# A change to a kernel

A Trainium2 kernel in Tile. Each change is traced through the code before it is run; then its result is given, and at the end why.

## The inputs

From the reference program:

~~~python
D_MODEL = 1024
BATCH = 1
SEQ = 2048
DEPTH = 1
HG_HEADS = 4
HG_KDIM = 128
HG_VDIM = 128
HG_WIDTH = HG_HEADS * HG_KDIM
CHUNK = 32
LRU_WIDTH = 512
LRU_BLOCKS = 8
LRU_BLOCK_DIM = LRU_WIDTH // LRU_BLOCKS
CONV_WIDTH = 4
LRU_C = 8.0
D_MIX = HG_WIDTH + LRU_WIDTH
D_IN = 4 * HG_WIDTH + 2 * LRU_WIDTH
D_FF = -(-8 * D_MODEL // (3 * 256)) * 256
EPS = 1e-6
kernel_name = 'hybrid_hgrn2_rglru_parallel_heads'
_drawn_inputs = setup_inputs
def setup_inputs(seed: int = 0) -> dict:
    key = jax.random.key(seed)
    ks = jax.random.split(key, 20)
    f32 = jnp.float32
    nrm = lambda k, shape, scale: (jax.random.normal(k, shape, f32) * scale)
    s_lru = jax.random.uniform(ks[12], (DEPTH, LRU_WIDTH), f32, 0.9, 0.999) ** (1.0 / LRU_C)
    return {
        'x': nrm(ks[0], (BATCH, SEQ, D_MODEL), 1.0),
        'mix_norm_w': 1.0 + nrm(ks[1], (DEPTH, D_MODEL), 0.02),
        'w_in': nrm(ks[2], (DEPTH, D_MODEL, D_IN), D_MODEL ** -0.5),
        'hg_lb': nrm(ks[3], (DEPTH + 1, HG_WIDTH), 0.5),
        'hg_norm_w': 1.0 + nrm(ks[4], (DEPTH, HG_VDIM), 0.02),
        'conv_w': nrm(ks[5], (DEPTH, CONV_WIDTH, LRU_WIDTH), CONV_WIDTH ** -0.5),
        'conv_b': nrm(ks[6], (DEPTH, LRU_WIDTH), 0.02),
        'lru_wa': nrm(ks[7], (DEPTH, LRU_BLOCKS, LRU_BLOCK_DIM, LRU_BLOCK_DIM), LRU_BLOCK_DIM ** -0.5),
        'lru_ba': nrm(ks[8], (DEPTH, LRU_WIDTH), 0.02),
        'lru_wx': nrm(ks[9], (DEPTH, LRU_BLOCKS, LRU_BLOCK_DIM, LRU_BLOCK_DIM), LRU_BLOCK_DIM ** -0.5),
        'lru_bx': nrm(ks[10], (DEPTH, LRU_WIDTH), 0.02),
        'lru_a': jnp.log(s_lru) - jnp.log1p(-s_lru),
        'w_out': nrm(ks[11], (DEPTH, D_MIX, D_MODEL), D_MIX ** -0.5),
        'ffn_norm_w': 1.0 + nrm(ks[13], (DEPTH, D_MODEL), 0.02),
        'w_gate_up': nrm(ks[14], (DEPTH, D_MODEL, 2 * D_FF), D_MODEL ** -0.5),
        'w_down': nrm(ks[15], (DEPTH, D_FF, D_MODEL), D_FF ** -0.5),
        'final_norm_w': 1.0 + nrm(ks[16], (D_MODEL,), 0.02),
    }
def setup_inputs(seed=0):
    import zlib
    import numpy as np
    out = dict(_drawn_inputs(seed))
    spreads = {}
    factors = {'mix_norm_w': 3.557,
     'hg_norm_w': 6.789,
     'lru_ba': 29.469,
     'lru_bx': 26.912,
     'ffn_norm_w': 11.897,
     'final_norm_w': 8.159,
     'conv_b': 3.298}
    for name, (base, spread) in spreads.items():
        noise = np.random.default_rng([zlib.crc32(name.encode()), seed]).standard_normal(out[name].shape)
        drawn = base * np.exp(spread * noise) if base else spread * noise
        out[name] = __import__('jax').numpy.asarray(drawn.astype(out[name].dtype))
    for name, factor in factors.items():
        out[name] = (out[name] * factor).astype(out[name].dtype)
    return out
~~~

## The kernel

This version passes the check below.

~~~python
from contextlib import ExitStack
import concourse.bass as bass
import concourse.tile as tile
from concourse import mybir
from concourse._compat import with_exitstack
from concourse.masks import make_identity
F32 = mybir.dt.float32
F32R = mybir.dt.float32r
AF = mybir.ActivationFunctionType
ALU = mybir.AluOpType
P = 128
SEQ = 2048
D = 1024
KT = D // P
HEADS = 4
NU = 4
DFF = 2816
NF = DFF // P
EPS = 1e-6
T = 1024
CW = 512
NC = T // CW
TPC = CW // P
NTT = T // P
SUB = 32
FG = 2
C_LB0, C_LB1, C_CONVW, C_CONVB, C_BA, C_BX, C_A, C_NW, C_HN = 0, 4, 8, 24, 28, 32, 36, 40, 48
N_COLS = 49
@with_exitstack
def hybrid_layer(ctx: ExitStack, tc: tile.TileContext, x, x_t, norm_w, cols, w_in, gate_w, w_out, w_gu, w_down, out):
    nc = tc.nc
    const = ctx.enter_context(tc.tile_pool(name="const", bufs=1))
    sb = ctx.enter_context(tc.tile_pool(name="sb", bufs=1))
    small = ctx.enter_context(tc.tile_pool(name="small", bufs=2))
    psp = ctx.enter_context(tc.tile_pool(name="ps", bufs=4, space=bass.MemoryType.PSUM))
    def f(t):
        return t.bitcast(F32)
    def page(nm, dt=F32):
        return sb.tile([P, CW], dt, tag="pg", name=nm, bufs=16)
    def late(nm):
        return sb.tile([P, CW], F32, tag="late", name=nm, bufs=6)
    def bank(nm):
        return psp.tile([P, CW], F32, tag="mm", name=nm)
    def aux(nm):
        return psp.tile([P, CW], F32, tag="aux", name=nm)
    ident = const.tile([P, P], F32, name="ident")
    make_identity(nc, ident)
    mask = const.tile([P, CW], mybir.dt.bfloat16, name="mask")
    nc.gpsimd.memset(mask, 1.0)
    nc.gpsimd.memset(mask.rearrange("p (n s) -> p n s", s=SUB)[:, :, 0:1], 0.0)
    sc_t = []
    for i in range(2):
        s = const.tile([P, TPC, P], F32, name=f"sct{i}")
        nc.gpsimd.memset(s, 0.0)
        sc_t.append(s)
    carry = const.tile([P, 2, HEADS, P], F32, name="carry")
    nc.gpsimd.memset(carry[:, 0], 0.0)
    hist = const.tile([P, NU, 3], F32, name="hist")
    nc.gpsimd.memset(hist, 0.0)
    hst = const.tile([P, NU], F32, name="hst")
    nc.gpsimd.memset(hst, 0.0)
    par = const.tile([P, N_COLS], F32, name="par")
    nc.sync.dma_start(out=par, in_=cols)
    ones = const.tile([P, 1], F32, name="ones")
    nc.gpsimd.memset(ones, 1.0)
    graw = sb.tile([P, D], F32, tag="raw", name="graw", bufs=2)
    nc.sync.dma_start(out=graw, in_=gate_w)
    gwh = const.tile([P, D], F32R, name="gwh")
    gwl = const.tile([P, D], F32R, name="gwl")
    nc.scalar.copy(out=gwh, in_=graw)
    nc.vector.tensor_tensor(out=gwl, in0=graw, in1=f(gwh), op=ALU.subtract)
    tinies = const.tile([P, 17, 4], F32, name="tinies")
    n4 = [0]
    def tiny():
        n4[0] += 1
        return tinies[:, n4[0] - 1, :]
    v = nc.vector
    mhalf = tiny()
    nc.gpsimd.memset(mhalf, -0.5)
    l0, l1 = par[:, C_LB0 : C_LB0 + 4], par[:, C_LB1 : C_LB1 + 4]
    lmax, le0, le1, lsum, lb, omlb, nomlb = (tiny() for _ in range(7))
    v.tensor_tensor(out=lmax, in0=l0, in1=l1, op=ALU.max)
    v.tensor_tensor(out=le0, in0=l0, in1=lmax, op=ALU.subtract)
    v.tensor_tensor(out=le1, in0=l1, in1=lmax, op=ALU.subtract)
    nc.scalar.activation(out=le0, in_=le0, func=AF.Exp)
    nc.scalar.activation(out=le1, in_=le1, func=AF.Exp)
    v.tensor_tensor(out=lsum, in0=le0, in1=le1, op=ALU.add)
    v.reciprocal(out=lsum, in_=lsum)
    v.tensor_tensor(out=lb, in0=le0, in1=lsum, op=ALU.mult)
    v.tensor_scalar(out=omlb, in0=lb, scalar1=-1.0, scalar2=1.0, op0=ALU.mult, op1=ALU.add)
    v.tensor_scalar(out=nomlb, in0=omlb, scalar1=-1.0, scalar2=None, op0=ALU.mult)
    za = par[:, C_A : C_A + 4]
    zabs, ze, zs, zs2, zp, zr, msp, nmsp = (tiny() for _ in range(8))
    v.tensor_scalar(out=zr, in0=za, scalar1=-1.0, scalar2=None, op0=ALU.mult)
    v.tensor_tensor(out=zabs, in0=za, in1=zr, op=ALU.max)
    nc.scalar.activation(out=ze, in_=zabs, func=AF.Exp, scale=-1.0)
    v.tensor_scalar(out=zr, in0=ze, scalar1=2.0, scalar2=None, op0=ALU.add)
    v.reciprocal(out=zr, in_=zr)
    v.tensor_tensor(out=zs, in0=ze, in1=zr, op=ALU.mult)
    v.tensor_tensor(out=zs2, in0=zs, in1=zs, op=ALU.mult)
    v.tensor_scalar(out=zp, in0=zs2, scalar1=1.0 / 15.0, scalar2=None, op0=ALU.mult)
    for c in (13.0, 11.0, 9.0, 7.0, 5.0, 3.0):
        v.scalar_tensor_tensor(out=zp, in0=zp, scalar=1.0 / c, in1=zs2, op0=ALU.add, op1=ALU.mult)
    v.scalar_tensor_tensor(out=zp, in0=zp, scalar=1.0, in1=zs, op0=ALU.add, op1=ALU.mult)
    v.tensor_scalar(out=zr, in0=za, scalar1=-1.0, scalar2=0.0, op0=ALU.mult, op1=ALU.max)
    v.scalar_tensor_tensor(out=zr, in0=zp, scalar=2.0, in1=zr, op0=ALU.mult, op1=ALU.add)
    v.tensor_scalar(out=msp, in0=zr, scalar1=8.0, scalar2=None, op0=ALU.mult)
    v.tensor_scalar(out=nmsp, in0=zr, scalar1=-8.0, scalar2=None, op0=ALU.mult)
    class Stream:
        def __init__(self, specs, depth):
            self.specs, self.depth, self.made, self.next = specs, depth, {}, 0
        def emit(self, i):
            src, nm = self.specs[i]
            raw = sb.tile([P, D], F32, tag="raw", name="raw_" + nm, bufs=2)
            nc.sync.dma_start(out=raw, in_=src)
            hi = sb.tile([P, D], F32R, tag="whi", name="whi_" + nm, bufs=5)
            lo = sb.tile([P, D], F32R, tag="wlo", name="wlo_" + nm, bufs=5)
            nc.scalar.copy(out=hi, in_=raw)
            v.tensor_tensor(out=lo, in0=raw, in1=f(hi), op=ALU.subtract)
            self.made[i] = (hi, lo)
        def take(self, n=1):
            res = []
            for i in range(self.next, self.next + n):
                if i not in self.made:
                    self.emit(i)
                res.append(self.made.pop(i))
            self.next += n
            return res
        def ahead(self, n):
            for i in range(self.next, min(self.next + n, len(self.specs))):
                if i not in self.made:
                    self.emit(i)
    specs = []
    for half in range(2):
        for s in range(24):
            specs.append((w_in[s], f"in{half}_{s}"))
        for c in range(NC):
            for s in range(8):
                specs.append((w_out[s], f"o{half}_{c}_{s}"))
        fs = 0
        pend = None
        for g0 in range(0, NF, FG):
            g = list(range(g0, min(g0 + FG, NF)))
            for j, ft in enumerate(g):
                specs.append((w_gu[ft], f"g{half}_{ft}"))
                specs.append((w_gu[NF + ft], f"u{half}_{ft}"))
                if j == 0 and pend:
                    specs += [(w_down[p], f"d{half}_{p}") for p in pend]
            pend = g
        specs += [(w_down[p], f"d{half}_{p}") for p in pend]
    ws = Stream(specs, 3)
    def wvec(i, nm):
        t = sb.tile([P, D], F32, tag="wb", name=nm, bufs=1)
        nc.sync.dma_start(out=t, in_=norm_w[i].partition_broadcast(P))
        return t
    def rstd_of(parts, nm):
        ss = small.tile([P, 4], F32, tag="ss", name="ss_" + nm, bufs=6)
        for i, p in enumerate(parts):
            junk = late("jk_%s_%d" % (nm, i))
            nc.scalar.activation(out=junk, in_=p, func=AF.Square, scale=1.0 / 32.0, accum_out=ss[:, i : i + 1])
        rs = ss[:, 2:3]
        v.scalar_tensor_tensor(out=rs, in0=ss[:, 0:1], scalar=EPS, in1=ss[:, 1:2], op0=ALU.add, op1=ALU.add)
        nc.gpsimd.tensor_tensor(out=rs, in0=rs, in1=mhalf[:, 0:1], op=ALU.pow)
        return rs
    def split(dst, src, scale=None):
        if scale is None:
            nc.scalar.copy(out=dst[0], in_=src)
            v.tensor_tensor(out=dst[1], in0=src, in1=f(dst[0]), op=ALU.subtract)
        else:
            nc.scalar.activation(out=dst[0], in_=src, func=AF.Copy, scale=scale)
            v.scalar_tensor_tensor(out=dst[1], in0=src, scalar=scale, in1=f(dst[0]), op0=ALU.mult, op1=ALU.subtract)
    def act_tile(nm):
        return sb.tile([P, 2, KT, CW], F32R, tag="actT", name=nm, bufs=2)
    def transpose_in(dst, tt, n, src, nm, scale=None):
        ps = aux("tp_%s_%d" % (nm, n))
        for j in range(4):
            nc.tensor.transpose(out=ps[:, j * P : (j + 1) * P], in_=src[:, j * P : (j + 1) * P], identity=ident)
        split([dst[:, s, n * 4 : n * 4 + 4, tt * P : (tt + 1) * P] for s in range(2)], ps.rearrange("p (k t) -> p k t", t=P), scale)
    def feat_mm(w, xt, nm):
        ps = bank(nm)
        whi, wlo = w
        for k in range(KT):
            hi, lo = xt[:, 0, k, :], xt[:, 1, k, :]
            ks = slice(k * P, (k + 1) * P)
            nc.tensor.matmul(ps, lhsT=whi[:, ks], rhs=hi, start=(k == 0), stop=False)
            nc.tensor.matmul(ps, lhsT=wlo[:, ks], rhs=hi, start=False, stop=False)
            nc.tensor.matmul(ps, lhsT=whi[:, ks], rhs=lo, start=False, stop=(k == KT - 1))
        return ps
    def tok_mm(w4, xt, tt, nm):
        ps = bank(nm)
        tsl = slice(tt * P, (tt + 1) * P)
        for k in range(KT):
            whi, wlo = w4[k // 2]
            ks = slice((k % 2) * CW, (k % 2 + 1) * CW)
            hi, lo = xt[:, 0, k, tsl], xt[:, 1, k, tsl]
            nc.tensor.matmul(ps, lhsT=hi, rhs=whi[:, ks], start=(k == 0), stop=False)
            nc.tensor.matmul(ps, lhsT=hi, rhs=wlo[:, ks], start=False, stop=False)
            nc.tensor.matmul(ps, lhsT=lo, rhs=whi[:, ks], start=False, stop=(k == KT - 1))
        return ps
    def hg_pre(h, psq, psf, nm):
        sq, sf, lg, b = page("sq" + nm), page("sf" + nm), page("lg" + nm), page("b" + nm)
        nc.scalar.activation(out=sq, in_=psq, func=AF.Sigmoid)
        nc.scalar.activation(out=sf, in_=psf, func=AF.Sigmoid)
        v.tensor_tensor(out=sq, in0=sq, in1=psq, op=ALU.mult)
        nc.scalar.activation(out=lg, in_=sf, func=AF.Ln, scale=omlb[:, h : h + 1], bias=lb[:, h : h + 1])
        v.tensor_scalar(out=sf, in0=sf, scalar1=nomlb[:, h : h + 1], scalar2=omlb[:, h : h + 1], op0=ALU.mult, op1=ALU.add)
        v.tensor_tensor_scan(out=b, data0=mask, data1=lg, initial=0.0, op0=ALU.mult, op1=ALU.add)
        b3 = b.rearrange("p (n s) -> p n s", s=SUB)
        eb, nx = page("eb" + nm), page("nx" + nm)
        nc.scalar.activation(out=eb, in_=b, func=AF.Exp)
        v.tensor_tensor(
            out=lg.rearrange("p (n s) -> p n s", s=SUB),
            in0=b3[:, :, SUB - 1 : SUB].broadcast_to([P, CW // SUB, SUB]),
            in1=b3,
            op=ALU.subtract,
        )
        def q5(t):
            return t.rearrange("p (n c h s) -> p n c h s", c=2, h=2, s=SUB)
        def ha(t):
            return t.rearrange("p (m h s) -> p m h s", h=2, s=SUB)
        nc.scalar.activation(out=ha(nx)[:, :, 0, :], in_=ha(lg)[:, :, 0, :], func=AF.Exp, scale=-1.0)
        nc.scalar.activation(out=ha(nx)[:, :, 1, :], in_=ha(b)[:, :, 1, :], func=AF.Exp, scale=-1.0)
        nc.scalar.activation(out=lg, in_=lg, func=AF.Exp)
        eB = small.tile([P, TPC, 4], F32, tag="eB", name="eB" + nm)
        v.tensor_copy(out=eB, in_=eb.rearrange("p (n j s) -> p n j s", j=4, s=SUB)[:, :, :, SUB - 1])
        G = small.tile([P, TPC, 4], F32, tag="G", name="G" + nm)
        m = ALU.mult
        v.tensor_copy(out=G[:, :, 1:2], in_=eB[:, :, 3:4])
        v.tensor_tensor(out=G[:, :, 2:3], in0=eB[:, :, 2:3], in1=eB[:, :, 3:4], op=m)
        v.tensor_tensor(out=G[:, :, 0:1], in0=G[:, :, 2:3], in1=eB[:, :, 1:2], op=m)
        v.tensor_tensor(out=G[:, :, 3:4], in0=G[:, :, 0:1], in1=eB[:, :, 0:1], op=m)
        def bc(t, j, w):
            return t[:, :, j : j + 1].broadcast_to([P, TPC, w])
        QI, W = page("QI" + nm), page("W" + nm)
        qv, ev, nv, iv, wv = q5(sq), q5(eb), q5(nx), q5(QI), q5(W)
        X, Y, A, B = 0, 1, 0, 1
        v.tensor_tensor(out=ha(QI)[:, :, A], in0=ha(sq)[:, :, A], in1=ha(eb)[:, :, A], op=m)
        v.tensor_tensor(out=wv[:, :, X, A], in0=qv[:, :, X, A], in1=nv[:, :, X, A], op=m)
        v.tensor_tensor(out=wv[:, :, X, B], in0=qv[:, :, X, B], in1=ev[:, :, X, B], op=m)
        v.tensor_tensor(out=ev[:, :, Y, A], in0=qv[:, :, Y, A], in1=nv[:, :, Y, A], op=m)
        v.tensor_tensor(out=ev[:, :, Y, B], in0=qv[:, :, Y, B], in1=ev[:, :, Y, B], op=m)
        v.tensor_tensor(out=iv[:, :, X, B], in0=wv[:, :, X, B], in1=bc(eB, 0, SUB), op=m)
        v.tensor_tensor(out=iv[:, :, Y, B], in0=ev[:, :, Y, B], in1=bc(eB, 2, SUB), op=m)
        hv = QI.rearrange("p (n c s) -> p n c s", c=2, s=2 * SUB)
        wh = W.rearrange("p (n c s) -> p n c s", c=2, s=2 * SUB)
        v.tensor_tensor(out=wh[:, :, Y], in0=hv[:, :, Y], in1=bc(eB, 1, 2 * SUB), op=m)
        v.tensor_tensor(out=hv[:, :, Y], in0=wh[:, :, Y], in1=bc(eB, 0, 2 * SUB), op=m)
        v.tensor_tensor(out=ha(nx)[:, :, A], in0=ha(sf)[:, :, A], in1=ha(lg)[:, :, A], op=m)
        v.tensor_tensor(out=ha(nx)[:, :, B], in0=ha(sf)[:, :, B], in1=ha(nx)[:, :, B], op=m)
        v.tensor_tensor(out=ha(lg)[:, :, B], in0=ha(sf)[:, :, B], in1=ha(lg)[:, :, B], op=m)
        v.tensor_tensor(
            out=q5(lg)[:, :, :, A], in0=q5(nx)[:, :, :, A], in1=G[:, :, 0:2].unsqueeze(3).broadcast_to([P, TPC, 2, SUB]), op=m
        )
        v.tensor_tensor(out=q5(lg)[:, :, X, B], in0=q5(lg)[:, :, X, B], in1=bc(G, 2, SUB), op=m)
        return dict(QI=QI, W=W, Wy=eb, K=nx, KU=lg, G=G)
    flip = [0]
    def hg_mid(h, c, st, vt, nm):
        hs = slice(h * P, (h + 1) * P)
        W, Wy, K, KU, G = (st[k] for k in ("W", "Wy", "K", "KU", "G"))
        pk = aux("pk" + nm)
        for n in range(TPC):
            nc.tensor.transpose(out=pk[:, n * P : (n + 1) * P], in_=KU[:, n * P : (n + 1) * P], identity=ident)
        kut = late("kut" + nm)
        nc.scalar.copy(out=kut, in_=pk)
        pc = aux("pc" + nm)
        H = P // 2
        for n in range(TPC):
            o = n * P
            nc.tensor.matmul(pc[0:H, o : o + P], lhsT=K[:, o : o + H], rhs=W[:, o : o + P], start=True, stop=True)
            nc.tensor.matmul(pc[H:P, o + H : o + P], lhsT=K[:, o + H : o + P], rhs=Wy[:, o + H : o + P], start=True, stop=True)
        sc = sc_t[flip[0] % 2]
        flip[0] += 1
        pc4 = pc.rearrange("p (n t) -> p n t", t=P)
        v.tensor_copy(out=sc[0:H, :, 0:H], in_=pc4[0:H, :, 0:H])
        v.tensor_copy(out=sc[:, :, H:P], in_=pc4[:, :, H:P])
        nc.gpsimd.affine_select(
            out=sc, in_=sc, pattern=[[0, TPC], [1, P]], compare_op=ALU.is_ge, fill=0.0, base=0, channel_multiplier=-1
        )
        pu = aux("pu" + nm)
        for n in range(TPC):
            nc.tensor.matmul(pu[:, n * P : (n + 1) * P], lhsT=kut[:, n * P : (n + 1) * P], rhs=vt[:, n, hs], start=True, stop=True)
        S = late("S" + nm)
        states = [carry[:, c % 2, h, :]] + [S[:, n * P : (n + 1) * P] for n in range(TPC - 1)] + [carry[:, 1 - c % 2, h, :]]
        for n in range(TPC):
            v.scalar_tensor_tensor(
                out=states[n + 1], in0=states[n], scalar=G[:, n, 3:4], in1=pu[:, n * P : (n + 1) * P], op0=ALU.mult, op1=ALU.add
            )
        st["S"], st["sc"] = states, sc
    def hg_post(h, st, vt, nm):
        hs = slice(h * P, (h + 1) * P)
        QI, S, sc = st["QI"], st["S"], st["sc"]
        po = aux("po" + nm)
        for n in range(TPC):
            ns = slice(n * P, (n + 1) * P)
            nc.tensor.matmul(po[:, ns], lhsT=QI[:, ns], rhs=S[n], start=True, stop=False)
            nc.tensor.matmul(po[:, ns], lhsT=sc[:, n, :], rhs=vt[:, n, hs], start=False, stop=True)
        ss = small.tile([P, TPC], F32, tag="oss", name="oss" + nm)
        jk = late("ojk" + nm)
        for n in range(TPC):
            ns = slice(n * P, (n + 1) * P)
            nc.scalar.activation(out=jk[:, ns], in_=po[:, ns], func=AF.Square, scale=float(P) ** -0.5, accum_out=ss[:, n : n + 1])
        v.tensor_scalar(out=ss, in0=ss, scalar1=EPS, scalar2=None, op0=ALU.add)
        nc.gpsimd.tensor_tensor(out=ss, in0=ss, in1=mhalf, op=ALU.pow)
        v.tensor_tensor(
            out=vt[:, :, hs], in0=po.rearrange("p (n e) -> p n e", e=P), in1=ss.unsqueeze(2).broadcast_to([P, TPC, P]), op=ALU.mult
        )
    def lru_pre(u, psx, psg, nm):
        xp = sb.tile([P, CW + 4], F32, tag="xp", name="xp" + nm, bufs=2)
        v.tensor_copy(out=xp[:, 0:3], in_=hist[:, u, :])
        nc.scalar.copy(out=xp[:, 3 : 3 + CW], in_=psx)
        nc.gpsimd.tensor_copy(out=hist[:, u, :], in_=xp[:, CW : CW + 3])
        gl = page("gl" + nm)
        nc.scalar.activation(out=gl, in_=psg, func=AF.Gelu_apprx_tanh)
        xc = page("xc" + nm)
        def cw(k):
            return par[:, C_CONVW + k * 4 + u : C_CONVW + k * 4 + u + 1]
        v.tensor_scalar(
            out=xc, in0=xp[:, 0:CW], scalar1=cw(0), scalar2=par[:, C_CONVB + u : C_CONVB + u + 1], op0=ALU.mult, op1=ALU.add
        )
        for k in range(1, 4):
            v.scalar_tensor_tensor(out=xc, in0=xp[:, k : k + CW], scalar=cw(k), in1=xc, op0=ALU.mult, op1=ALU.add)
        xh, xl = page("xh" + nm, dt=F32R), page("xl" + nm, dt=F32R)
        split((xh, xl), xc)
        return gl, xc, xh, xl
    def lru_post(u, gl, xc, xh, xl, y, nm):
        pr, pi = aux("pr" + nm), aux("pi" + nm)
        for m, pg in enumerate((pr, pi)):
            gs = slice((m * NU + u) * P, (m * NU + u + 1) * P)
            nc.tensor.matmul(pg, lhsT=gwh[:, gs], rhs=xh, start=True, stop=False)
            nc.tensor.matmul(pg, lhsT=gwl[:, gs], rhs=xh, start=False, stop=False)
            nc.tensor.matmul(pg, lhsT=gwh[:, gs], rhs=xl, start=False, stop=True)
        r, ig, t = late("r" + nm), late("ig" + nm), late("t" + nm)
        us = slice(u, u + 1)
        nc.scalar.activation(out=r, in_=pr, func=AF.Sigmoid, bias=par[:, C_BA + u : C_BA + u + 1])
        nc.scalar.activation(out=ig, in_=pi, func=AF.Sigmoid, bias=par[:, C_BX + u : C_BX + u + 1])
        nc.scalar.activation(out=t, in_=r, func=AF.Tanh, scale=msp[:, us])
        nc.scalar.activation(out=r, in_=r, func=AF.Exp, scale=nmsp[:, us])
        nc.gpsimd.tensor_tensor(out=ig, in0=ig, in1=xc, op=ALU.mult)
        v.tensor_tensor(out=xc, in0=r, in1=r, op=ALU.mult)
        v.scalar_tensor_tensor(out=t, in0=xc, scalar=1.0, in1=t, op0=ALU.add, op1=ALU.mult)
        nc.scalar.activation(out=t, in_=t, func=AF.Sqrt)
        v.tensor_tensor(out=ig, in0=ig, in1=t, op=ALU.mult)
        v.tensor_tensor_scan(out=t, data0=r, data1=ig, initial=hst[:, us], op0=ALU.mult, op1=ALU.add)
        nc.gpsimd.tensor_copy(out=hst[:, us], in_=t[:, CW - 1 : CW])
        v.tensor_tensor(out=y[:, u, :], in0=t, in1=gl, op=ALU.mult)
    def norm_first():
        xn = act_tile("xn0_0")
        for tt in range(TPC):
            nm = f"x0_0_{tt}"
            xs = load_x(0, 0, tt, nm)
            if tt == 0:
                ws.ahead(1)
                wmix = wvec(0, "wmix")
                ws.ahead(2)
            rs = rstd_of(xs, nm)
            for n in range(2):
                v.scalar_tensor_tensor(
                    out=xs[n], in0=xs[n], scalar=rs, in1=wmix[:, n * CW : (n + 1) * CW], op0=ALU.mult, op1=ALU.mult
                )
                transpose_in(xn, tt, n, xs[n], nm)
        return xn
    def load_x(half, c, tt, nm):
        r0 = half * T + c * CW + tt * P
        xs = []
        for n in range(2):
            p = sb.tile([P, CW], F32, tag="xin", name=f"{nm}_{n}", bufs=4)
            nc.sync.dma_start(out=p, in_=x[r0 : r0 + P, n * CW : (n + 1) * CW])
            xs.append(p)
        return xs
    def norm_stats(half, c):
        dg, pbc = late(f"dg{half}_{c}"), aux(f"tpb{half}_{c}")
        for tt in range(TPC):
            nm = f"x{half}_{c}_{tt}"
            rs = rstd_of(load_x(half, c, tt, nm), nm)
            ts = slice(tt * P, (tt + 1) * P)
            nc.gpsimd.tensor_scalar(out=dg[:, ts], in0=ident, scalar1=rs, scalar2=None, op0=ALU.mult)
            nc.tensor.matmul(pbc[:, ts], lhsT=ones.broadcast_to([P, P]), rhs=dg[:, ts], start=True, stop=True)
        return pbc
    def norm_apply(half, c, pbc):
        xn = act_tile(f"xn{half}_{c}")
        o = half * T + c * CW
        for k in range(KT):
            p = sb.tile([P, CW], F32, tag="xin", name=f"xk{half}_{c}_{k}", bufs=4)
            nc.sync.dma_start(out=p, in_=x_t[k * P : (k + 1) * P, o : o + CW])
            v.scalar_tensor_tensor(out=p, in0=p, scalar=par[:, C_NW + k : C_NW + k + 1], in1=pbc, op0=ALU.mult, op1=ALU.mult)
            split([xn[:, s, k, :] for s in range(2)], p)
        return xn
    for half in range(2):
        t0 = half * T
        if half == 0:
            xt = [norm_first()]
            ws.ahead(4)
            st1 = norm_stats(0, 1)
        for c in range(NC):
            if c == 1:
                xt.append(norm_apply(half, c, st1))
            xn = xt[c]
            if c == 0:
                wv = ws.take(4)
            vt = sb.tile([P, TPC, CW], F32, tag="big", name=f"v{half}_{c}", bufs=4)
            if c == 0:
                vts = []
            vts.append(vt)
            for tt in range(TPC):
                ps = tok_mm(wv, xn, tt, f"pv{half}_{c}_{tt}")
                nc.scalar.copy(out=vt[:, tt, :], in_=ps)
        ys = [sb.tile([P, NU, CW], F32, tag="big", name=f"y{half}_{c}", bufs=4) for c in range(NC)]
        pend = []
        def run_pending():
            for p in pend:
                p.pop(0)()
            pend[:] = [p for p in pend if p]
        for s in range(8):
            i = s // 2
            ws.ahead(2)
            wa, wb = ws.take(2)
            ws.ahead(2)
            for c in range(NC):
                nm = f"{half}_{s}_{c}"
                pa = feat_mm(wa, xt[c], "pa" + nm)
                pb = feat_mm(wb, xt[c], "pb" + nm)
                if s % 2 == 0:
                    st = hg_pre(i, pa, pb, nm)
                    nxt = [
                        lambda i=i, st=st, c=c, nm=nm: hg_mid(i, c, st, vts[c], nm),
                        lambda i=i, st=st, c=c, nm=nm: hg_post(i, st, vts[c], nm),
                    ]
                else:
                    r = lru_pre(i, pa, pb, nm)
                    nxt = [lambda i=i, r=r, c=c, nm=nm: lru_post(i, *r, ys[c], nm)]
                run_pending()
                pend.append(nxt)
        wg = ws.take(4)
        mixes = []
        for c in range(NC):
            sgs = []
            for tt in range(TPC):
                ps = tok_mm(wg, xt[c], tt, f"pg{half}_{c}_{tt}")
                run_pending()
                sg = page(f"sg{half}_{c}_{tt}")
                nc.scalar.activation(out=sg, in_=ps, func=AF.Silu)
                v.tensor_tensor(out=vts[c][:, tt, :], in0=vts[c][:, tt, :], in1=sg, op=ALU.mult)
            mx = act_tile(f"mx{half}_{c}")
            for tt in range(TPC):
                transpose_in(mx, tt, 0, vts[c][:, tt, :], f"o{half}_{c}_{tt}", par[:, C_HN : C_HN + 1])
            for u in range(NU):
                split([mx[:, s, 4 + u, :] for s in range(2)], ys[c][:, u, :])
            mixes.append(mx)
        wffn = wvec(1, f"wffn{half}")
        hp = [[None, None] for _ in range(NTT)]
        ht = []
        for c in range(NC):
            for n in range(2):
                wo = ws.take(4)
                for tt in range(TPC):
                    g = c * TPC + tt
                    nm = f"h{half}_{g}_{n}"
                    xr = sb.tile([P, CW], F32, tag="xin", name="xr" + nm, bufs=4)
                    nc.sync.dma_start(out=xr, in_=x[t0 + g * P : t0 + (g + 1) * P, n * CW : (n + 1) * CW])
                    ps = tok_mm(wo, mixes[c], tt, "po" + nm)
                    hp[g][n] = page(nm)
                    v.tensor_tensor(out=hp[g][n], in0=xr, in1=ps, op=ALU.add)
            hn = act_tile(f"hn{half}_{c}")
            ht.append(hn)
            for tt in range(TPC):
                g = c * TPC + tt
                nm = f"hs{half}_{g}"
                rs = rstd_of(hp[g], nm)
                for n in range(2):
                    p = sb.tile([P, CW], F32, tag="xin", name=f"{nm}_{n}", bufs=4)
                    v.scalar_tensor_tensor(
                        out=p, in0=hp[g][n], scalar=rs, in1=wffn[:, n * CW : (n + 1) * CW], op0=ALU.mult, op1=ALU.mult
                    )
                    transpose_in(hn, tt, n, p, nm)
        wfin = wvec(2, f"wfin{half}")
        def down(tiles, gi, last):
            wd = ws.take(len(tiles))
            for g in range(NTT):
                for n in range(2):
                    ps = bank(f"pd{half}_{gi}_{g}_{n}")
                    tsl, nsl = slice(g * P, (g + 1) * P), slice(n * CW, (n + 1) * CW)
                    for j, a in enumerate(tiles):
                        whi, wlo = wd[j]
                        nc.tensor.matmul(ps, lhsT=a[:, 0, tsl], rhs=whi[:, nsl], start=(j == 0), stop=False)
                        nc.tensor.matmul(ps, lhsT=a[:, 0, tsl], rhs=wlo[:, nsl], start=False, stop=False)
                        nc.tensor.matmul(ps, lhsT=a[:, 1, tsl], rhs=whi[:, nsl], start=False, stop=(j == len(tiles) - 1))
                    v.tensor_tensor(out=hp[g][n], in0=hp[g][n], in1=ps, op=ALU.add)
                if last:
                    rs = rstd_of(hp[g], f"f{half}_{g}")
                    r0 = t0 + g * P
                    for n in range(2):
                        nsl = slice(n * CW, (n + 1) * CW)
                        v.scalar_tensor_tensor(
                            out=hp[g][n], in0=hp[g][n], scalar=rs, in1=wfin[:, nsl], op0=ALU.mult, op1=ALU.mult
                        )
                        nc.sync.dma_start(out=out[r0 : r0 + P, nsl], in_=hp[g][n])
        prev = None
        gi = 0
        for g0 in range(0, NF, FG):
            tiles = []
            for j, ft in enumerate(range(g0, min(g0 + FG, NF))):
                wa, wb = ws.take(2)
                at = sb.tile([P, 2, T], F32R, tag="big", name=f"a{half}_{ft}", bufs=4)
                tiles.append(at)
                for c in range(NC):
                    nm = f"{half}_{ft}_{c}"
                    pa = feat_mm(wa, ht[c], "fg" + nm)
                    pb = feat_mm(wb, ht[c], "fu" + nm)
                    st = sb.tile([P, CW + 4], F32, tag="xp", name="st" + nm, bufs=2)[:, 0:CW]
                    nc.scalar.activation(out=st, in_=pa, func=AF.Silu)
                    v.tensor_tensor(out=st, in0=st, in1=pb, op=ALU.mult)
                    split([at[:, s, c * CW : (c + 1) * CW] for s in range(2)], st)
                if j == 0 and prev:
                    down(prev, gi, False)
                    gi += 1
            prev = tiles
        if half == 0:
            st0, st1 = norm_stats(1, 0), norm_stats(1, 1)
            xt = [norm_apply(1, 0, st0)]
        down(prev, gi, True)
_INS = ["x", "x_t", "norm_w", "cols", "w_in", "gate_w", "w_out", "w_gu", "w_down"]
def _layout(i):
    import numpy as np
    a = {k: np.asarray(t) for k, t in i.items()}
    W = 512
    def by_rows(w):
        n = w.shape[1] // W
        w = w.reshape(4, 2, P, n, W).transpose(3, 0, 2, 1, 4)
        return w.reshape(n * 4, P, D)
    def by_cols(w):
        n = w.shape[1] // P
        return w.reshape(KT, P, n, P).transpose(2, 1, 0, 3).reshape(n, P, D)
    w = a["w_in"][0]
    q, f_, v_, g_, lx, lg = (w[:, j * W : (j + 1) * W] for j in range(6))
    units = [by_rows(v_)]
    for j in range(4):
        s = slice(j * P, (j + 1) * P)
        units += [by_cols(t[:, s]) for t in (q, f_, lx, lg)]
    units.append(by_rows(g_))
    def col(t):
        return t.reshape(-1, 4, P).transpose(2, 0, 1).reshape(P, -1)
    cols = [col(t) for t in (a["hg_lb"], a["conv_w"][0], a["conv_b"], a["lru_ba"], a["lru_bx"], a["lru_a"])]
    cols = np.concatenate(cols + [a["mix_norm_w"][0].reshape(KT, P).T, a["hg_norm_w"][0][:, None]], axis=1)
    gate_w = np.zeros((P, 2, NU, P), np.float32)
    for m, t in enumerate((a["lru_wa"][0], a["lru_wx"][0])):
        for b in range(8):
            o = (b % 2) * 64
            gate_w[o : o + 64, m, b // 2, o : o + 64] = t[b]
    return {
        "x": a["x"][0],
        "x_t": a["x"][0].T,
        "norm_w": np.stack([a["mix_norm_w"][0], a["ffn_norm_w"][0], a["final_norm_w"]]),
        "cols": cols,
        "w_in": np.concatenate(units, axis=0),
        "gate_w": gate_w.reshape(P, D),
        "w_out": by_rows(a["w_out"][0]),
        "w_gu": by_cols(a["w_gate_up"][0]),
        "w_down": a["w_down"][0].reshape(NF, P, D),
    }
def kernel(**inputs):
    import numpy as np
    import concourse.bacc as bacc
    from concourse.bass_utils import run_bass_kernel_spmd
    laid = _layout(inputs)
    nc = bacc.Bacc("TRN2", target_bir_lowering=False, num_devices=1, dynamic_dma_scratch_size=1024)
    arrays, args = {}, []
    for name in _INS:
        t = np.ascontiguousarray(laid[name])
        arrays["in_" + name] = t
        args.append(nc.dram_tensor("in_" + name, t.shape, mybir.dt.from_np(t.dtype), kind="ExternalInput").ap())
    o = nc.dram_tensor("out_h", (SEQ, D), mybir.dt.float32, kind="ExternalOutput").ap()
    with tile.TileContext(nc, schedule_with_timeline_sim=True) as tc:
        hybrid_layer(tc, *args, o)
    r = run_bass_kernel_spmd(nc, [arrays], core_ids=[0])
    return r.results[0]["out_h"].reshape(1, SEQ, D)
~~~

## The check

Each version is built for the chip and then run in the instruction-level simulator with its race detector on. The run must end, and the outputs must be finite and agree with the reference within bounds. A version can fail by a data race, a semaphore race, a deadlock, NaN or inf, wrong values, a read of memory that it has not written, or a refusal by the build. The simulator fills memory that was never written with NaN and refuses most reads of bytes that still belong to an earlier tile. Tile gives a tile its slot at its first write; tiles of one tag take their slots in the order in which the code first writes them, while other ready work may be reordered; a deadlock over slots is found when the kernel is built.

## Change 1, to the kernel above

~~~diff
--- before.py
+++ after.py
@@ -490,7 +490,8 @@
                     r0 = t0 + g * P
                     for n in range(2):
                         nsl = slice(n * CW, (n + 1) * CW)
-                        v.scalar_tensor_tensor(
+                        e = nc.gpsimd if n == 0 and g < NTT - 1 else v
+                        e.scalar_tensor_tensor(
                             out=hp[g][n], in0=hp[g][n], scalar=rs, in1=wfin[:, nsl], op0=ALU.mult, op1=ALU.mult
                         )
                         nc.sync.dma_start(out=out[r0 : r0 + P, nsl], in_=hp[g][n])
~~~

### Trace

1. The diff has one hunk, inside `down`, under `if last:`. The line `v.scalar_tensor_tensor(out=hp[g][n], in0=hp[g][n], scalar=rs, in1=wfin[:, nsl], op0=ALU.mult, op1=ALU.mult)` now goes through `e`, which is `nc.gpsimd` for n == 0 and g < NTT - 1, else `v`. Buffers touched: page tiles `hp[g][0]` (tag "pg"), `rs = ss[:, 2:3]` (tag "ss", 6 slots), `wfin` (tag "wb", 1 slot). No PSUM bank, no new tile, no changed shape.

2. Which trips move? NTT = T // P = 1024 // 128 = 8. For g = 0, n = 0: gpsimd; n = 1: vector. For g = 3: the same split. For g = 7: `g < 7` is false, so both halves are on vector. `down(prev, gi, True)` runs once per half, so 7 × 2 = 14 instructions move to GpSimd. The name `e` is local to `down`; no outer `e` is read there.

3. Is each operand in memory that GpSimd can reach? `hp[g][n] = page(nm)` comes from `sb`, SBUF. `rs` comes from `small`, SBUF. `wfin` comes from `wvec`, tag "wb" in `sb`, SBUF. The Trainium skill states that GpSimd cannot touch PSUM; the PSUM operand `ps` is consumed by the preceding `v.tensor_tensor(out=hp[g][n], in0=hp[g][n], in1=ps, op=ALU.add)`, which stays on vector. Memory placement closes.

4. Is the instruction itself legal on GpSimd? The kernel already issues `nc.gpsimd.tensor_tensor` with `ALU.mult` and `ALU.pow`, and `nc.gpsimd.tensor_scalar(out=dg[:, ts], in0=ident, scalar1=rs, ...)`, which takes a [P, 1] pointer scalar in fp32. No printed line issues `scalar_tensor_tensor` on GpSimd. The fused form takes two SBUF tensor inputs and one pointer scalar, all fp32, with both operations multiply. GpSimd is described with two read FIFOs, so two tensor streams are available to one instruction. The skill pages list `tensor_tensor`, `iota`, `memset` and `tensor_copy` for this engine and say nothing of the fused form either way. This remains a residual question about the builder, with no printed line that refuses it.

5. Is `rs` written before the GpSimd read? In `rstd_of`, `nc.scalar.activation(... accum_out=ss[:, i : i + 1])` fills columns 0 and 1; vector writes column 2; then `nc.gpsimd.tensor_tensor(out=rs, in0=rs, in1=mhalf[:, 0:1], op=ALU.pow)` writes the same column. The moved instruction is therefore a GpSimd reader of a GpSimd result. The skill warns that successive Pool instructions are no barrier between Q7 cores when one reads partitions another core wrote. Here every operand covers partitions 0 to 127 with identical partition mapping, so core k reads `rs` on its own 16k to 16k+15. The dependence is also through a tile, which Tile's tracking sees as read-after-write.

6. Is `hp[g][0]` ordered? Its writer is the vector add with `ps`; ACT squares read it in `rstd_of`; then GpSimd overwrites it. The write follows `rs`, which needs the squares, and Tile records the cross-engine read and write as well. The consumer `nc.sync.dma_start(out=out[r0 : r0 + P, nsl], in_=hp[g][n])` follows in program order and gets a wait on the GpSimd write. The DMA is issued from SP and reads the same tile, so it names the right bytes.

7. In-place operation: `out` and `in0` are identical addresses at unit step, 512 elements. Each element is read before its own product is written. The passing code already does `nc.gpsimd.tensor_tensor(out=ig, in0=ig, in1=xc, ...)` on a [128, 512] tile; the access patterns coincide exactly, so no partial overlap exists.

8. Slots: could a cycle appear? "pg" holds 16 tiles, exactly the 16 `hp` tiles. In half 1 new pages wait for output DMAs of half 0, which wait for the GpSimd products. Those need `rs`, squares in `late`, and `wfin`. Before `down(prev, gi, True)`, `norm_stats(1, ...)` puts four `dg` scalings per call on GpSimd; they come earlier in order and depend on x loads, not on pages. "wb" next gets `wffn1`, after all readers of `wfin0`. Nothing early awaits a later GpSimd write, so no cycle forms.

9. Values: (hp × rs) × wfin in fp32, the same order of operands and operations as before; a rounding difference is far below the bounds. Shared-port contention with vector only delays.

10. Forecast: the ordering, slots and values all close. The riskiest new access is the GpSimd read of `rs` and overwrite of `hp[g][0]`, closed by the tracked dependences and the sync DMA that follows. The remaining doubt is whether the build accepts `scalar_tensor_tensor` on GpSimd.

Verdict before the run: it passes the check (chance of passing: 80 in 100).

### Result

The version was refused by the build.

~~~text
ValueError: I-7842: Engine Pool is invalid for TensorScalarPtr instruction. Must be DVE. A scalar_tensor_tensor runs only on the Vector engine (DVE), and the compiler refuses the program. Use nc.vector.scalar_tensor_tensor
  line 574, in kernel: hybrid_layer(tc, *args, o)
  line 521, in hybrid_layer: down(prev, gi, True)
  line 494, in down: e.scalar_tensor_tensor(
~~~

## Trying a fix

Step 4 left this open: `e.scalar_tensor_tensor(` at line 494 becomes a TensorScalarPtr instruction on engine Pool whenever `e` is `nc.gpsimd`, and the message allows that instruction only on DVE. The repair must supply both products on GpSimd through forms already printed there: `tensor_scalar` with `rs`, then `tensor_tensor` with `wfin`.

~~~diff
--- before.py
+++ after.py
@@ -491,8 +491,11 @@
                     for n in range(2):
                         nsl = slice(n * CW, (n + 1) * CW)
-                        e = nc.gpsimd if n == 0 and g < NTT - 1 else v
-                        e.scalar_tensor_tensor(
-                            out=hp[g][n], in0=hp[g][n], scalar=rs, in1=wfin[:, nsl], op0=ALU.mult, op1=ALU.mult
-                        )
+                        if n == 0 and g < NTT - 1:
+                            nc.gpsimd.tensor_scalar(out=hp[g][n], in0=hp[g][n], scalar1=rs, scalar2=None, op0=ALU.mult)
+                            nc.gpsimd.tensor_tensor(out=hp[g][n], in0=hp[g][n], in1=wfin[:, nsl], op=ALU.mult)
+                        else:
+                            v.scalar_tensor_tensor(
+                                out=hp[g][n], in0=hp[g][n], scalar=rs, in1=wfin[:, nsl], op0=ALU.mult, op1=ALU.mult
+                            )
                         nc.sync.dma_start(out=out[r0 : r0 + P, nsl], in_=hp[g][n])
         prev = None
~~~

Both GpSimd forms are already built elsewhere in the kernel, one with `rs` as pointer scalar and one as an in-place multiply on 512 columns. The order of the two products stays the same. The 14 moved trips now take 28 GpSimd instructions and add no tile, so space totals and slot order do not change. Both instructions cover the same 128 partitions, and Tile orders the second before the output DMA. A hidden second fault looks unlikely. Chance of passing: 94 in 100.

The patched version passed the check.

The run confirms that the build accepts both GpSimd instructions and that outputs, slots and ordering pass; it was not run on a chip. The patch cures the fault and keeps all 14 trips off the Vector engine, giving up only the fused form: 28 instructions replace 14. "The repair must supply both products on GpSimd" is too strong: `split` already scales by a [P, 1] operand with `nc.scalar.activation`, which could form the first product.

## Why change 1 failed

The deciding rule comes from the build's message: the fused `scalar_tensor_tensor` is a Vector engine instruction, whatever its operands, slots or order of events. Before the change every such call in the kernel was issued on `v`, and that engine choice is what protected these lines.

On a chip. The build refuses this version, so no program exists and nothing reaches a chip.

The trace in hindsight. Step 4 went wrong. It noted that "No printed line issues `scalar_tensor_tensor` on GpSimd", then argued that "two tensor streams are available to one instruction" and left "a residual question about the builder, with no printed line that refuses it". Read FIFOs were taken as evidence that the fused instruction exists on that engine, which they do not show. The calls cited, `tensor_tensor` and `tensor_scalar`, are different builder methods.

The printed kernel held a hint: every `scalar_tensor_tensor` is written on `v`, while its Pool arithmetic on two tensors or on a tensor and a scalar uses `tensor_tensor` and `tensor_scalar`. That pattern suggests the rule without proving it; the message states it.

Step 10 named this doubt but ranked the `rs` read and the `hp[g][0]` overwrite as the riskiest access, and the forecast went to a pass. The count in step 2, 7 × 2 = 14 moved trips, holds. The first run stopped at the build and tested neither the ordering nor the slots; the patched version, which keeps those GpSimd accesses, passed with them.

To carry over. When a change moves an instruction to another engine, check that this exact instruction is allowed there: a `scalar_tensor_tensor` belongs to the Vector engine only, even where `tensor_tensor` and `tensor_scalar` run on GpSimd.
